# A change to a kernel

A Trainium2 kernel in Tile. Each change is traced through the code before it is run; then its result is given, and at the end why.

## The inputs

From the reference program:

~~~python
D_MODEL = 1024
BATCH = 1
SEQ = 1024
DEPTH = 1
CHUNK = 64
PLE_DIM = 256
HG_HEADS = 4
HG_DK = 128
HG_DV = (D_MODEL // 2) // HG_HEADS
HG_WIDTH = HG_HEADS * HG_DV
ML_HEADS = 4
ML_DV = (D_MODEL // 2) // ML_HEADS
ML_DQK = ML_DV // 2
ML_WIDTH = ML_HEADS * ML_DV
MIX_WIDTH = HG_WIDTH + ML_WIDTH
CONV_K = 4
D_FF = ((8 * D_MODEL + 3 * 256 - 1) // (3 * 256)) * 256
ALPHA = float((2 * DEPTH) ** 0.25)
BETA = float((8 * DEPTH) ** -0.25)
LN_EPS = 1e-5
RMS_EPS = 1e-6
ML_I_BIAS = -2.0
ML_F_BIAS_LO = 3.0
ML_F_BIAS_HI = 6.0
PROJ_SIZES = (
    HG_HEADS * HG_DK,
    HG_HEADS * HG_DK,
    HG_WIDTH,
    HG_WIDTH,
    ML_HEADS * ML_DQK,
    ML_HEADS * ML_DQK,
    ML_WIDTH,
    ML_WIDTH,
    ML_HEADS,
    ML_HEADS,
)
PROJ_WIDTH = sum(PROJ_SIZES)
kernel_name = "hymba_hgrn2_mlstm_deepnorm_block"
_first_inputs = setup_inputs
_narrow_inputs = setup_inputs
~~~

The reference program's inputs, by name, type and shape:

~~~text
x: float32 [1, 1024, 1024]
p: float32 [1, 1, 1024, 256]
w_in: float32 [1, 1024, 3592]
b_in: float32 [1, 3592]
hg_lb_logits: float32 [2, 512]
ml_conv_w: float32 [1, 4, 512]
ml_conv_b: float32 [1, 512]
hg_norm_g: float32 [1, 512]
ml_norm_g: float32 [1, 512]
w_out: float32 [1, 1024, 1024]
ln1_g: float32 [1, 1024]
ln1_b: float32 [1, 1024]
w_ffn_gate: float32 [1, 1024, 2816]
w_ffn_up: float32 [1, 1024, 2816]
w_ffn_down: float32 [1, 2816, 1024]
ln2_g: float32 [1, 1024]
ln2_b: float32 [1, 1024]
ple_w_proj: float32 [1, 256, 1024]
ple_w_gate: float32 [1, 1024, 1024]
ple_b_gate: float32 [1, 1024]
~~~

## The kernel

This version passes the check below.

~~~python
from contextlib import ExitStack
import numpy as np
import concourse.bass as bass
import concourse.tile as tile
from concourse import mybir
from concourse._compat import with_exitstack
F32 = mybir.dt.float32
F32R = mybir.dt.float32r
U8 = mybir.dt.uint8
AF = mybir.ActivationFunctionType
OP = mybir.AluOpType
AX = mybir.AxisListType
PSUM = bass.MemoryType.PSUM
DRAM = bass.MemoryType.DRAM
P = 128
S = 1024
D = 1024
NC = 8
KT = 8
DFF = 2816
NF = DFF // P
HB = 512
LEVELS = (1, 2, 4, 8, 16, 32, 64)
ALPHA = 2.0 ** 0.25
LN_EPS = 1e-5
RMS_EPS = 1e-6
NEG = -1e30
class Ctx:
    pass
@with_exitstack
def block_kernel(ctx, tc, a, out):
    g = Ctx()
    g.tc, g.nc, g.a, g.out = tc, tc.nc, a, out
    nc = tc.nc
    g.act, g.dve, g.pool, g.pe, g.sp = nc.scalar, nc.vector, nc.gpsimd, nc.tensor, nc.sync
    consts = ctx.enter_context(tc.tile_pool(name="consts", bufs=1))
    dram = ctx.enter_context(tc.tile_pool(name="dram", bufs=1, space=DRAM))
    xt = ctx.enter_context(tc.tile_pool(name="xt", bufs=4))
    mp = ctx.enter_context(tc.tile_pool(name="mp", bufs=16))
    g.hv_d = dram.tile([NC, P, 512], F32, name="hv_d")
    g.mv_d = dram.tile([NC, P, 512], F32, name="mv_d")
    g.mq_d = dram.tile([NC, P, 4, P], F32, name="mq_d")
    g.x1_d = dram.tile([NC, P, D], F32, name="x1_d")
    g.pp_d = dram.tile([NC, P, D], F32, name="pp_d")
    g.h_d = dram.tile([NF, P, S], F32, name="h_d")
    def const(name, p_=consts):
        t = p_.tile(list(a[name].shape), F32, name="c_" + name, bufs=1)
        g.sp.dma_start(t, a[name])
        return t
    def big(name):
        return xt.tile([P, KT, HB], F32R, tag="big", bufs=4, name=name)
    def mtile(name):
        return mp.tile([P, HB], F32, tag="m", bufs=16, name=name)
    def split(hi, lo, raw):
        g.act.copy(hi, raw)
        g.dve.tensor_sub(lo, raw, hi.bitcast(F32))
    def mm3(acc, lhs, rhs, first, last):
        (lh, ll), (rh, rl) = lhs, rhs
        g.pe.matmul(acc, lh, rh, start=first, stop=False)
        g.pe.matmul(acc, lh, rl, start=False, stop=False)
        g.pe.matmul(acc, ll, rh, start=False, stop=last)
    def weights(pool_, width, nraw, nhl):
        def wtile(src, n=1024):
            raw = pool_.tile([P, width], F32, name="wraw", bufs=nraw)
            g.sp.dma_start(raw[:, :n], src)
            hi = pool_.tile([P, width], F32R, name="whi", bufs=nhl)
            lo = pool_.tile([P, width], F32R, name="wlo", bufs=nhl)
            split(hi[:, :n], lo[:, :n], raw[:, :n])
            return hi, lo
        return wtile
    def bcast(nm, p_, n=D):
        t = p_.tile([P, n], F32, name="b_" + nm, bufs=1)
        g.sp.dma_start(t, bass.AP(tensor=a[nm].tensor, offset=a[nm].offset, ap=[[0, P], [1, n]]))
        return t
    g.const, g.big, g.mtile, g.split, g.mm3, g.weights, g.bcast = const, big, mtile, split, mm3, weights, bcast
    g.ident = const("ident")
    g.ln1c = const("ln1c")
    g.m8 = consts.tile([P, 8], F32)
    g.dve.memset(g.m8, -0.5)
    def ln_rows(y, p_):
        st = p_.tile([P, 2, 6], F32, name="st6")
        for s in range(2):
            g.dve.bn_stats(st[:, s], y[:, s * HB:(s + 1) * HB])
        mv = p_.tile([P, 2], F32, name="mvs")
        g.dve.bn_aggr(mv, st)
        ve = p_.tile([P, 1], F32, name="ve")
        g.dve.tensor_scalar(ve, mv[:, 1:2], LN_EPS, None, op0=OP.add)
        rs = p_.tile([P, 1], F32, name="rsd")
        g.pool.tensor_tensor(rs, ve, g.m8[:, :1], op=OP.pow)
        g.dve.tensor_scalar(y, y, mv[:, 0:1], rs, op0=OP.subtract, op1=OP.mult)
    g.ln_rows = ln_rows
    g.mix = {}
    with tc.tile_pool(name="wp", bufs=3) as wp:
        g.wp = wp
        g.wtile = weights(wp, 1056, 2, 3)
        with ExitStack() as es:
            mixers(g, es)
        with ExitStack() as es:
            out_proj(g, es)
    with ExitStack() as es:
        ffn_up(g, es)
    with ExitStack() as es:
        ffn_down(g, es)
def mixers(g, es):
    a, act, dve, pool, pe, sp = g.a, g.act, g.dve, g.pool, g.pe, g.sp
    wtile, mm3, split, mtile = g.wtile, g.mm3, g.split, g.mtile
    ident = g.ident
    kc = es.enter_context(g.tc.tile_pool(name="kc", bufs=1))
    mx = es.enter_context(g.tc.tile_pool(name="mx", bufs=2))
    ps = es.enter_context(g.tc.tile_pool(name="psA", bufs=1, space=PSUM))
    def bank(tag, shape, name):
        return ps.tile(shape, F32, tag=tag, bufs={"ft": 2, "hg": 3, "ml": 3}[tag], name=name)
    xh, xl = [], []
    for b in range(2):
        xh.append(g.big("xh"))
        xl.append(g.big("xl"))
    def load_x(k):
        for b in range(2):
            raw = mtile("xraw")
            act.dma_start(raw, a["xT"][:, k, b * HB:(b + 1) * HB])
            split(xh[b][:, k], xl[b][:, k], raw)
    mvg = [wtile(a["wt0"][:, kk], 1056) for kk in range(2)]
    gts = kc.tile([P, NC, 8], F32)
    accs = [bank(("ft", "ft", "hg", "hg", "hg", "ml", "ml", "ml")[t], [P, 512], f"tok{t}") for t in range(NC)]
    def xs(t, k):
        tt = slice((t % 4) * P, (t % 4 + 1) * P)
        return xh[t // 4][:, k, tt], xl[t // 4][:, k, tt]
    def ws(hl, k, n):
        return tuple(w[:, (k % 4) * n:(k % 4 + 1) * n] for w in hl[k // 4])
    for k in range(KT):
        load_x(k)
        for t in range(NC):
            mm3(accs[t][:, :264], xs(t, k), ws(mvg, k, 264), k == 0, k == KT - 1)
    btok = g.bcast("btok", kc, 1032)
    fbias = g.const("fbias", kc)
    lbl = g.const("lbl", kc)
    convw = g.const("convw", kc)
    convb = g.const("convb", kc)
    normg = g.const("normg", kc)
    causal = g.const("causal", kc)
    eye4 = g.const("eye4", kc)
    def stage(nm):
        return mx.tile([P, HB], F32, name="st", bufs=2)
    def put_tok(c, acc, off, n, dst):
        vs = stage("vs")
        dve.tensor_add(vs[:, :n], acc[:, :n], btok[:, off:off + n])
        if n == 264:
            dve.tensor_copy(gts[:, c], vs[:, 256:264])
        act.dma_start(dst, vs[:, 0:256])
    for t in range(NC):
        put_tok(t, accs[t], 0, 264, g.mv_d[t, :, 0:256])
    def tok_group(nm, off, dst, d0):
        hl = [wtile(a[nm][:, kk], 1024) for kk in range(2)]
        for t in range(NC):
            acc = bank("ft", [P, 512], "ft")
            for k in range(KT):
                mm3(acc[:, :256], xs(t, k), ws(hl, k, 256), k == 0, k == KT - 1)
            put_tok(t, acc, off, 256, dst[t, :, d0:d0 + 256])
    def f_tile(i, evac):
        hi, lo = (t[:, :1024].rearrange("p (k f) -> p k f", k=KT) for t in wtile(a["wf"][i]))
        for b in range(2):
            acc = bank("ft", [P, 512], "ft")
            for k in range(KT):
                mm3(acc, (hi[:, k], lo[:, k]), (xh[b][:, k], xl[b][:, k]), k == 0, k == KT - 1)
            evac(b, acc)
    tok_group("wt1", 264, g.mv_d, 256)
    sm = {}
    for nm in ("ab", "en", "u1", "cr", "lf", "ig"):
        sm[nm] = kc.tile([P, NC, 4], F32, name="gp_" + nm)
    z = gts[:, :, 4:8]
    ab, en, u1, cr = sm["ab"], sm["en"], sm["u1"], sm["cr"]
    dve.scalar_tensor_tensor(ab, z, -1.0, z, op0=OP.mult, op1=OP.max)
    act.activation(en, ab, AF.Exp, scale=-1.0)
    dve.tensor_scalar(u1, en, 1.0, None, op0=OP.add)
    act.activation(ab, u1, AF.Ln)
    dve.scalar_tensor_tensor(cr, u1, -1.0, en, op0=OP.add, op1=OP.subtract)
    dve.reciprocal(u1, u1)
    dve.tensor_mul(cr, cr, u1)
    dve.tensor_sub(ab, ab, cr)
    dve.scalar_tensor_tensor(sm["lf"], z, 0.0, ab, op0=OP.min, op1=OP.subtract)
    dve.tensor_copy(sm["ig"], gts[:, :, 0:4])
    nfb = kc.tile([P, 4], F32)
    dve.tensor_scalar(nfb, fbias[:, 0:4], -1.0, None, op0=OP.mult)
    lb = kc.tile([P, 4], F32)
    omlb = kc.tile([P, 4], F32)
    le = kc.tile([P, 4, 2], F32)
    lm = kc.tile([P, 4], F32)
    dve.tensor_max(lm, lbl[:, :, 0], lbl[:, :, 1])
    for r in range(2):
        dve.tensor_sub(le[:, :, r], lbl[:, :, r], lm)
    act.activation(le, le, AF.Exp)
    dve.tensor_add(lm, le[:, :, 0], le[:, :, 1])
    dve.reciprocal(lm, lm)
    dve.tensor_mul(lb, le[:, :, 0], lm)
    dve.tensor_mul(omlb, le[:, :, 1], lm)
    for j in range(4):
        up = mx.tile([P, 3 + S], F32, name="upad", bufs=1)
        dve.memset(up[:, 0:3], 0.0)
        def conv_evac(b, acc):
            act.activation(up[:, 3 + b * HB:3 + (b + 1) * HB], acc, AF.Identity,
                           bias=fbias[:, 8 + j:9 + j], scale=1.0)
            r = stage("st")
            s0 = b * HB
            dve.tensor_scalar(r, up[:, s0:s0 + HB], convw[:, j, 0:1], convb[:, j:j + 1], op0=OP.mult, op1=OP.add)
            for k in range(1, 4):
                dve.scalar_tensor_tensor(r, up[:, s0 + k:s0 + k + HB], convw[:, j, k:k + 1], r,
                                         op0=OP.mult, op1=OP.add)
            act.activation(r, r, AF.Silu)
            act.dma_start(g.mq_d[4 * b:4 * b + 4, :, j].rearrange("c p t -> p c t"),
                          r.rearrange("p (c t) -> p c t", c=4))
        f_tile(8 + j, conv_evac)
    def staged(nm, n=512):
        t = g.wp.tile([P, 1056], F32, name="wraw", bufs=2)
        sp.dma_start(t[:, :n], a[nm].rearrange("p h t -> p (h t)"))
        return t[:, :n].rearrange("p (h t) -> p h t", t=P)
    sel = kc.tile([P, 2, P], F32R)
    selr = staged("sel")
    dve.tensor_copy(sel, selr[:, 0:2])
    lhsD = [kc.tile([P, P], F32R, name=f"lhsD{i}") for i in range(2)]
    wrow = [kc.tile([P, P], F32R, name=f"wrow{i}") for i in range(2)]
    for i in range(2):
        dve.tensor_copy(lhsD[i], selr[:, 2])
        dve.tensor_copy(wrow[i], selr[:, 3])
    ind = staged("ind")
    rhsD = [kc.tile([P, 4, P], F32R, name="rhsD0")] * 2
    dve.tensor_copy(rhsD[0], ind)
    rcol = [kc.tile([64, P], F32, name=f"rcol{i}") for i in range(2)]
    for i in range(2):
        dve.memset(rcol[i], 0.0)
    lvl = kc.tile([P, 7, 256], U8)
    for l0, l1 in ((0, 4), (4, 7)):
        n = (l1 - l0) * 256
        raw = g.wp.tile([P, 1056], F32, name="wraw", bufs=2)
        rv = raw[:, :n].rearrange("p (l t) -> p l t", t=256)
        sp.dma_start(rv, a["lvl"][:, l0:l1])
        dve.tensor_copy(lvl[:, l0:l1], rv)
    ones_row = kc.tile([4, P], F32)
    dve.memset(ones_row, 1.0)
    Cst = kc.tile([P, 2, 129], F32)
    dve.memset(Cst, 0.0)
    mst = [kc.tile([4, 1], F32, name=f"mst{i}") for i in range(2)]
    dve.memset(mst[0], 0.0)
    mixT = g.mix
    for k in (4, 5, 6, 7, 0, 1, 2, 3):
        for b in range(2):
            mixT[k, b] = mtile(f"mix{k}")
    def rms(tag, views, scale_r):
        sq = mx.tile([P, 4, P], F32, name="sq", bufs=1)
        for sl, v in views:
            act.activation(sq[:, sl], v, AF.Square)
        ss = mx.tile([P, 4], F32, name="ss" + tag)
        dve.tensor_reduce(ss, sq, axis=AX.X, op=OP.add)
        if scale_r is not None:
            dve.tensor_mul(ss, ss, scale_r)
            dve.tensor_mul(ss, ss, scale_r)
        dve.tensor_scalar(ss, ss, 1.0 / P, RMS_EPS, op0=OP.mult, op1=OP.add)
        rs = mx.tile([P, 4], F32, name="rs" + tag)
        pool.tensor_tensor(rs, ss, g.m8[:, :4], op=OP.pow)
        if scale_r is not None:
            dve.tensor_mul(rs, rs, scale_r)
        on = mx.tile([P, 4, P], F32, name="on" + tag, bufs=1)
        for sl, v in views:
            n = len(range(4)[sl])
            dve.tensor_mul(on[:, sl], v, rs[:, sl][:, :, None].to_broadcast([P, n, P]))
        return on
    def mlstm(c):
        i = c % 2
        qk = mx.tile([P, 4, P], F32, name="mqk")
        sp.dma_start(qk, g.mq_d[c])
        v = mx.tile([P, 4, 129], F32, name="mv")
        sp.dma_start(v[:, :, 0:P], g.mv_d[c].rearrange("p (h d) -> p h d", h=4))
        dve.memset(v[:, :, P:P + 1], 1.0)
        pg = bank("ml", [P, 2, P], "pg")
        pe.transpose(pg[0:4, 0], sm["ig"][:, c], ident)
        pe.transpose(pg[0:4, 1], sm["lf"][:, c], ident)
        mprev, mnew = mst[i], mst[1 - i]
        def row(nm, dt=F32, bufs=1):
            return mx.tile([4, P], dt, name=nm, bufs=bufs)
        gg = row("g")
        dve.tensor_tensor_scan(gg, ones_row, pg[0:4, 1], 0.0, op0=OP.mult, op1=OP.add)
        ar = row("ar")
        dve.tensor_sub(ar, pg[0:4, 0], gg)
        M = row("M")
        dve.tensor_tensor_scan(M, ar, ar, mprev, op0=OP.max, op1=OP.max)
        dve.tensor_add(mnew, gg[:, P - 1:P], M[:, P - 1:P])
        nme = mx.tile([4, 1], F32, name="nme")
        dve.tensor_scalar(nme, M[:, P - 1:P], -1.0, None, op0=OP.mult)
        mt = row("mt")
        dve.tensor_add(mt, gg, M)
        act.activation(rcol[i][32:36], mt, AF.Exp, scale=-1.0)
        act.activation(rcol[i][0:4], ar, AF.Exp, bias=nme, scale=1.0)
        wi = row("wi")
        act.activation(wi, M, AF.Exp, bias=mprev, scale=-1.0)
        mh = row("mh", F32R)
        dve.tensor_scalar(mh, M, -1.0, None, op0=OP.mult)
        ml = row("ml")
        dve.scalar_tensor_tensor(ml, M, -1.0, mh.bitcast(F32), op0=OP.mult, op1=OP.subtract)
        eb = eye4[0:4, :, None].to_broadcast([4, 4, P])
        dve.tensor_mul(rhsD[i][0:4], mh.bitcast(F32)[:, None, :].to_broadcast([4, 4, P]), eb)
        dve.tensor_mul(rhsD[i][32:36], ml[:, None, :].to_broadcast([4, 4, P]), eb)
        ah = row("ah", F32R)
        dve.tensor_copy(ah, ar)
        dve.tensor_copy(lhsD[i][64:68], ah.bitcast(F32))
        dve.tensor_sub(lhsD[i][96:100], ar, ah.bitcast(F32))
        wh = row("wh", F32R)
        dve.tensor_copy(wh, wi)
        dve.tensor_copy(wrow[i][0:4], wh.bitcast(F32))
        dve.tensor_sub(wrow[i][32:36], wi, wh.bitcast(F32))
        pc = bank("ml", [P, 64], "pc")
        pe.transpose(pc, rcol[i], ident[0:64, 0:64])
        cols = mx.tile([P, 64], F32, name="cols")
        act.copy(cols, pc)
        pw = bank("ml", [P, 2, P], "pw")
        for p in range(2):
            pe.matmul(pw[:, p], sel[:, p], wrow[i], start=True, stop=True)
        qw = mx.tile([P, 2, P], F32, name="qw", bufs=1)
        dve.scalar_tensor_tensor(qw, qk[:, 0:2], 0.125, pw, op0=OP.mult, op1=OP.mult)
        wold = mx.tile([P, 2], F32, name="wold")
        dve.tensor_copy(wold, pw[:, :, P - 1])
        pd = bank("ml", [P, 4, P], "pd")
        pe.matmul(pd, lhsD[i], rhsD[i], start=True, stop=True)
        E = mx.tile([P, 4, P], F32, name="E")
        dve.tensor_tensor(E, pd, causal[:, None, :].to_broadcast([P, 4, P]), op=OP.min)
        act.activation(E, E, AF.Exp)
        for q in range(2):
            pr = slice(64 * q, 64 * q + 64)
            pq = bank("ml", [P, 2, P], "pq")
            for p in range(2):
                pe.matmul(pq[:, p], qk[pr, 2 + p], qk[pr, p], start=True, stop=True)
            Eq = E[:, q::2]
            dve.scalar_tensor_tensor(Eq, pq, 0.125, Eq, op0=OP.mult, op1=OP.mult)
        pk = bank("ml", [P, 2, P], "pk")
        for p in range(2):
            pe.transpose(pk[:, p], qk[:, 2 + p], ident)
        kws = mx.tile([P, 4, 64], F32, name="kws", bufs=1)
        dve.tensor_mul(kws, pk.rearrange("p a (b d) -> p (a b) d", b=2),
                       cols[:, 0:4, None].to_broadcast([P, 4, 64]))
        views = []
        den = mx.tile([P, 4], F32, name="den")
        for q in range(2):
            pr = slice(64 * q, 64 * q + 64)
            pn = bank("ml", [P, 2, 129], "pn")
            for p in range(2):
                pe.matmul(pn[:, p], E[:, 2 * p + q], v[:, 2 * p + q], start=True, stop=c == 0)
                if c:
                    pe.matmul(pn[:, p], qw[pr, p], Cst[pr, p], start=False, stop=True)
            dn = den[:, q::2]
            dve.tensor_max(dn, pn[:, :, P], cols[:, 32 + q:36:2])
            dve.scalar_tensor_tensor(dn, pn[:, :, P], -1.0, dn, op0=OP.mult, op1=OP.max)
            views.append((slice(q, 4, 2), pn[:, :, 0:P]))
        dve.reciprocal(den, den)
        if c < NC - 1:
            pst = bank("ml", [P, 2, 129], "pst")
            for h in range(4):
                pe.matmul(pst[64 * (h % 2):64 * (h % 2) + 64, h // 2], kws[:, h], v[:, h], start=True, stop=True)
            for p in range(2):
                dve.scalar_tensor_tensor(Cst[:, p], Cst[:, p], wold[:, p:p + 1], pst[:, p], op0=OP.mult, op1=OP.add)
        on = rms("m", views, den)
        pt = bank("ml", [P, 4, P], "pt")
        for h in range(4):
            pe.transpose(pt[:, h], on[:, h], ident)
        tt = slice((c % 4) * P, (c % 4 + 1) * P)
        for h in range(4):
            act.copy(mixT[4 + h, c // 4][:, tt], pt[:, h])
    for c in range(NC):
        mlstm(c)
    def hf_tile(h):
        r = []
        def evac(b, acc):
            f = mx.tile([P, HB], F32, name="f")
            k = mx.tile([P, HB], F32, name="k")
            act.activation(f, acc, AF.Sigmoid, bias=fbias[:, h:h + 1], scale=1.0)
            act.activation(k, acc, AF.Sigmoid, bias=nfb[:, h:h + 1], scale=-1.0)
            dve.tensor_scalar(f, f, omlb[:, h:h + 1], lb[:, h:h + 1], op0=OP.mult, op1=OP.add)
            dve.tensor_scalar(k, k, omlb[:, h:h + 1], None, op0=OP.mult)
            r.append((f, k))
        f_tile(h, evac)
        return r
    def hq_tile(h):
        r = []
        def evac(b, acc):
            q = mx.tile([P, HB], F32, name="q")
            act.activation(q, acc, AF.Silu, bias=fbias[:, 4 + h:5 + h], scale=1.0)
            r.append(q)
        f_tile(4 + h, evac)
        return r
    state = {}
    def hgrn(h, b, q, k, f):
        v = mx.tile([P, 4, P], F32, name="hv")
        sp.dma_start(v, g.hv_d[4 * b:4 * b + 4, :, h * P:(h + 1) * P].rearrange("c p d -> p c d"))
        q, k, f = (t.rearrange("p (c t) -> p c t", c=4) for t in (q, k, f))
        A = mx.tile([P, 4, P], F32, name="A")
        pd = bank("hg", [P, 4, P], "sc")
        for c in range(4):
            pe.matmul(pd[:, c], k[:, c], q[:, c], start=True, stop=True)
        dve.tensor_mul(A, pd, ident[:, None, :].to_broadcast([P, 4, P]))
        dve.tensor_mul(q, q, f)
        tot = f.rearrange("p c t -> p (c t)")
        for li, L in enumerate(LEVELS):
            pd = bank("hg", [P, 4, P], "sc")
            n = 2 * L
            if L == 64:
                for c in range(4):
                    pe.matmul(pd[0:64, c, 0:64], k[:, c, 0:64], q[:, c, 64:128], start=True, stop=True)
                act.copy(A[0:64, :, 64:128], pd[0:64, :, 0:64])
            else:
                for c in range(4):
                    pe.matmul(pd[:, c], k[:, c], q[:, c], start=True, stop=True)
                vw = lambda t: t.rearrange("p h (b n) -> p (h b) n", n=n)[:, :, L:n]
                dve.copy_predicated(vw(A), lvl[:, li].rearrange("p (b l) -> p b l", l=L), vw(pd))
            nb = 256 // L
            tv = tot.rearrange("p (b two) -> p b two", two=2)
            qv = q.rearrange("p h (b n) -> p (h b) n", n=n)[:, :, L:n]
            kv = k.rearrange("p h (b n) -> p (h b) n", n=n)[:, :, 0:L]
            dve.tensor_mul(qv, qv, tv[:, :, 0:1].to_broadcast([P, nb, L]))
            dve.tensor_mul(kv, kv, tv[:, :, 1:2].to_broadcast([P, nb, L]))
            nt = mx.tile([P, nb], F32, name=f"tot{L}", bufs=1 if L < 64 else 2)
            dve.tensor_mul(nt, tv[:, :, 0], tv[:, :, 1])
            tot = nt
        pk = bank("hg", [P, 4, P], "pkt")
        for c in range(4):
            pe.transpose(pk[:, c], k[:, c], ident)
        kt = mx.tile([P, 4, P], F32, name="kt", bufs=1)
        act.copy(kt, pk)
        pst = bank("hg", [P, 4, P], "hst")
        for c in range(4):
            pe.matmul(pst[:, c], kt[:, c], v[:, c], start=True, stop=True)
        Sn = mx.tile([P, 4, P], F32, name="Sn", bufs=2)
        for c in range(4):
            prev = Sn[:, c - 1] if c else state.get(h)
            if prev is None:
                dve.tensor_copy(Sn[:, c], pst[:, c])
            else:
                dve.scalar_tensor_tensor(Sn[:, c], prev, tot[:, c:c + 1], pst[:, c], op0=OP.mult, op1=OP.add)
        po = bank("hg", [P, 4, P], "po")
        for c in range(4):
            prev = Sn[:, c - 1] if c else state.get(h)
            pe.matmul(po[:, c], A[:, c], v[:, c], start=True, stop=prev is None)
            if prev is not None:
                pe.matmul(po[:, c], q[:, c], prev, start=False, stop=True)
        state[h] = Sn[:, 3]
        on = rms("h", [(slice(0, 4), po)], None)
        pt = bank("hg", [P, 4, P], "pt")
        for c in range(4):
            pe.transpose(pt[:, c], on[:, c], ident)
        act.copy(mixT[h, b], pt.rearrange("p c t -> p (c t)"))
    def head(h):
        fk = hf_tile(h)
        qs = hq_tile(h)
        for b in range(2):
            hgrn(h, b, qs[b], fk[b][1], fk[b][0])
    for hp in range(2):
        tok_group(f"wt{2 + hp}", 520 + 256 * hp, g.hv_d, 256 * hp)
        head(2 * hp)
        head(2 * hp + 1)
    for j in (4, 5, 6, 7, 0, 1, 2, 3):
        def gate_evac(b, acc):
            r = stage("st")
            act.activation(r, acc, AF.Silu if j < 4 else AF.Sigmoid, bias=fbias[:, 12 + j:13 + j], scale=1.0)
            m = mixT[j, b]
            dve.scalar_tensor_tensor(m, m, normg[:, j:j + 1], r, op0=OP.mult, op1=OP.mult)
        f_tile(12 + j, gate_evac)
KORD = (4, 5, 6, 7, 0, 1, 2, 3)
def out_proj(g, es):
    a, act, dve, pool, pe, sp = g.a, g.act, g.dve, g.pool, g.pe, g.sp
    wtile, mm3, split = g.wtile, g.mm3, g.split
    lnp = es.enter_context(g.tc.tile_pool(name="lnp", bufs=2))
    ps = es.enter_context(g.tc.tile_pool(name="psB", bufs=1, space=PSUM))
    ln1g, ln1b = g.bcast("ln1g", lnp), g.bcast("ln1b", lnp)
    g.x1T = {}
    def acc_bank(name):
        return ps.tile([P, 512], F32, tag="wo", bufs=6, name=name)
    def w_out(b):
        mh, ml = g.big("mixh"), g.big("mixl")
        for k in KORD:
            split(mh[:, k], ml[:, k], g.mix[k, b])
        ys = [lnp.tile([P, D], F32, name="y", bufs=5) for _ in range(4)]
        for t in range(4):
            act.dma_start(ys[t], a["x"][(4 * b + t) * P:(4 * b + t + 1) * P])
        for s in range(2):
            accs = [acc_bank(f"wo{t}") for t in range(4)]
            for i, k in enumerate(KORD):
                if i % 2 == 0:
                    hi, lo = wtile(a["wo"][s, k // 2])
                ks = slice((k % 2) * HB, (k % 2 + 1) * HB)
                for t in range(4):
                    tt = slice(t * P, (t + 1) * P)
                    mm3(accs[t], (mh[:, k, tt], ml[:, k, tt]), (hi[:, ks], lo[:, ks]), i == 0, i == KT - 1)
            for t in range(4):
                hs = slice(s * HB, (s + 1) * HB)
                dve.scalar_tensor_tensor(ys[t][:, hs], ys[t][:, hs], ALPHA, accs[t], op0=OP.mult, op1=OP.add)
        for t in range(4):
            g.ln_rows(ys[t], lnp)
        for k in range(KT):
            pt = ps.tile([P, 4, P], F32, tag="pt", bufs=2, name="pt")
            for t in range(4):
                pe.transpose(pt[:, t], ys[t][:, k * P:(k + 1) * P], g.ident)
            g.x1T[k, b] = g.mtile(f"x1T{k}")
            act.activation(g.x1T[k, b], pt.rearrange("p c t -> p (c t)"), AF.Identity,
                           bias=g.ln1c[:, 1, k:k + 1], scale=g.ln1c[:, 0, k:k + 1])
        for t in range(4):
            dve.tensor_mul(ys[t], ys[t], ln1g)
            dve.tensor_add(ys[t], ys[t], ln1b)
            act.dma_start(g.x1_d[4 * b + t], ys[t])
    for b in range(2):
        w_out(b)
    wpp = [wtile(a["wpp"][s]) for s in range(2)]
    for b in range(2):
        ph, pl = (t[:, :1024].rearrange("p (k t) -> p k t", k=2) for t in wtile(a["pT"][b]))
        for t in range(4):
            tt = slice(t * P, (t + 1) * P)
            for s in range(2):
                pp = acc_bank("pp")
                for k in range(2):
                    ks = slice(k * HB, (k + 1) * HB)
                    mm3(pp, (ph[:, k, tt], pl[:, k, tt]), tuple(w[:, ks] for w in wpp[s]), k == 0, k == 1)
                r = lnp.tile([P, HB], F32, name="ppo")
                act.copy(r, pp)
                act.dma_start(g.pp_d[4 * b + t, :, s * HB:(s + 1) * HB], r)
def ffn_up(g, es):
    a, act, dve, pool, pe, sp = g.a, g.act, g.dve, g.pool, g.pe, g.sp
    cb = es.enter_context(g.tc.tile_pool(name="cb", bufs=3))
    fw = es.enter_context(g.tc.tile_pool(name="fw", bufs=4))
    ps = es.enter_context(g.tc.tile_pool(name="psC", bufs=2, space=PSUM))
    x = g.x1T
    def summed(name):
        return fw.tile([P, HB], F32, tag="ws", bufs=3, name=name)
    def combo(t, terms):
        for k in range(4):
            (k0, b0), op = terms[0], None
            raw = x[k0 + k, b0]
            if len(terms) > 1:
                (k1, b1), op = terms[1]
                raw = summed("xs")
                dve.tensor_tensor(raw, x[k0 + k, b0], x[k1 + k, b1], op=op)
            g.split(t[:, k], t[:, 4 + k], raw)
        return t
    def cbt(name):
        return cb.tile([P, KT, HB], F32R, tag="cb", bufs=3, name=name)
    ADD, SUB = OP.add, OP.subtract
    XA = combo(g.big("XA"), [(0, 0)])
    XB = combo(g.big("XB"), [(0, 0), ((4, 0), ADD)])
    XC = combo(g.big("XC"), [(4, 1)])
    XD = combo(g.big("XD"), [(0, 1), ((4, 1), ADD)])
    XE = combo(cbt("XE"), [(0, 0), ((4, 1), ADD)])
    XF = combo(cbt("XF"), [(0, 1), ((0, 0), SUB)])
    XG = combo(cbt("XG"), [(4, 0), ((4, 1), SUB)])
    def product(name, wa, wb, op, xc):
        raw = wa
        if wb is not None:
            raw = summed("wsum")
            dve.tensor_tensor(raw, wa, wb, op=op)
        hi = fw.tile([P, 4, P], F32R, name="fhi", bufs=8)
        lo = fw.tile([P, 4, P], F32R, name="flo", bufs=8)
        g.split(hi.rearrange("p k f -> p (k f)"), lo.rearrange("p k f -> p (k f)"), raw)
        acc = ps.tile([P, HB], F32, tag="q", bufs=8, name=name)
        for k in range(4):
            g.mm3(acc, (hi[:, k], lo[:, k]), (xc[:, k], xc[:, 4 + k]), k == 0, k == 3)
        return acc
    def keep(acc, name):
        t = fw.tile([P, HB], F32, tag="S", bufs=3, name=name)
        act.copy(t, acc)
        return t
    for f in range(NF):
        G = fw.tile([P, 1024], F32, name="wG", bufs=2)
        sp.dma_start(G, a["wg"][f])
        U = fw.tile([P, 1024], F32, name="wU", bufs=2)
        sp.dma_start(U, a["wu"][f])
        g0, g1, u0, u1 = G[:, 0:HB], G[:, HB:], U[:, 0:HB], U[:, HB:]
        s3 = keep(product("m3", u0, u1, SUB, XA), "s3")
        m5 = product("m5", u1, None, None, XB)
        c12 = g.mtile("c12")
        dve.tensor_add(c12, m5, s3)
        s2 = keep(product("m2", g0, None, None, XD), "s2")
        d = g.mtile("d")
        pool.tensor_sub(d, s3, s2)
        m4 = product("m4", g1, g0, SUB, XC)
        c21 = g.mtile("c21")
        dve.tensor_add(c21, m4, s2)
        sil1 = g.mtile("sil1")
        act.activation(sil1, c21, AF.Silu)
        s1 = keep(product("m1", g0, u1, ADD, XE), "s1")
        pool.tensor_add(d, d, s1)
        w = g.mtile("w")
        pool.tensor_sub(w, c21, c12)
        dve.tensor_add(w, w, d)
        m6 = product("m6", g0, u0, ADD, XF)
        h1 = g.mtile("h1")
        dve.tensor_add(h1, m6, d)
        dve.tensor_mul(h1, h1, sil1)
        act.dma_start(g.h_d[f, :, HB:], h1)
        m7 = product("m7", g1, u1, ADD, XG)
        sil0 = g.mtile("sil0")
        dve.tensor_add(sil0, m7, w)
        act.activation(sil0, sil0, AF.Silu)
        dve.tensor_mul(sil0, sil0, c12)
        act.dma_start(g.h_d[f, :, 0:HB], sil0)
def ffn_down(g, es):
    a, act, dve, pool, pe, sp = g.a, g.act, g.dve, g.pool, g.pe, g.sp
    mm3, split = g.mm3, g.split
    wd = es.enter_context(g.tc.tile_pool(name="wd", bufs=3))
    fp = es.enter_context(g.tc.tile_pool(name="fp", bufs=2))
    ps = es.enter_context(g.tc.tile_pool(name="psD", bufs=1, space=PSUM))
    wtile = g.weights(wd, 1024, 3, 3)
    ln2g, ln2b, pleb = (g.bcast(n, fp) for n in ("ln2g", "ln2b", "pleb"))
    def acc_bank(name):
        return ps.tile([P, 512], F32, tag="dn", bufs=6, name=name)
    def down(b):
        ys = [fp.tile([P, D], F32, name="y", bufs=8) for _ in range(4)]
        for t in range(4):
            act.dma_start(ys[t], g.x1_d[4 * b + t])
        for s in range(2):
            accs = [acc_bank(f"dn{t}") for t in range(4)]
            for f in range(NF):
                if f % 2 == 0:
                    hi, lo = wtile(a["wd"][s, f // 2])
                ks = slice((f % 2) * HB, (f % 2 + 1) * HB)
                hr = g.mtile("hr")
                sp.dma_start(hr, g.h_d[f, :, b * HB:(b + 1) * HB])
                hh = fp.tile([P, HB], F32R, name="hh", bufs=3)
                hl = fp.tile([P, HB], F32R, name="hl", bufs=3)
                split(hh, hl, hr)
                for t in range(4):
                    tt = slice(t * P, (t + 1) * P)
                    mm3(accs[t], (hh[:, tt], hl[:, tt]), (hi[:, ks], lo[:, ks]), f == 0, f == NF - 1)
            for t in range(4):
                ss = slice(s * HB, (s + 1) * HB)
                dve.scalar_tensor_tensor(ys[t][:, ss], ys[t][:, ss], ALPHA, accs[t], op0=OP.mult, op1=OP.add)
        x2h, x2l = g.big("x2h"), g.big("x2l")
        for t in range(4):
            tt = slice(t * P, (t + 1) * P)
            g.ln_rows(ys[t], fp)
            dve.tensor_mul(ys[t], ys[t], ln2g)
            dve.tensor_add(ys[t], ys[t], ln2b)
            for j in range(2):
                pt = ps.tile([P, 4, P], F32, tag="pt", bufs=2, name="pt")
                for q in range(4):
                    pe.transpose(pt[:, q], ys[t][:, (4 * j + q) * P:(4 * j + q + 1) * P], g.ident)
                js = slice(4 * j, 4 * j + 4)
                split(x2h[:, js, tt], x2l[:, js, tt], pt)
        return ys, x2h, x2l
    def ple(b, ys, x2h, x2l):
        for s in range(2):
            ss = slice(s * HB, (s + 1) * HB)
            w4 = None
            accs = [acc_bank(f"pg{t}") for t in range(4)]
            for k in range(KT):
                if k % 2 == 0:
                    hi, lo = wtile(a["wpg"][s, k // 2])
                ks = slice((k % 2) * HB, (k % 2 + 1) * HB)
                for t in range(4):
                    tt = slice(t * P, (t + 1) * P)
                    mm3(accs[t], (x2h[:, k, tt], x2l[:, k, tt]), (hi[:, ks], lo[:, ks]), k == 0, k == KT - 1)
            for t in range(4):
                pp = g.mtile("pp")
                sp.dma_start(pp, g.pp_d[4 * b + t, :, ss])
                zg = fp.tile([P, HB], F32, name="zg")
                dve.tensor_add(zg, accs[t], pleb[:, ss])
                act.activation(zg, zg, AF.Sigmoid)
                dve.tensor_mul(zg, zg, pp)
                o = fp.tile([P, HB], F32, name="o")
                dve.tensor_add(o, zg, ys[t][:, ss])
                act.dma_start(g.out[(4 * b + t) * P:(4 * b + t + 1) * P, ss], o)
    parts = [down(b) for b in range(2)]
    for b in range(2):
        ple(b, *parts[b])
def _layout(inputs):
    i = {k: np.asarray(v) for k, v in inputs.items()}
    c = np.ascontiguousarray
    w = i["w_in"][0]
    bi = i["b_in"][0]
    HQ, HF, HV, HG, MQ, MK, MV, MO, GT = 0, 512, 1024, 1536, 2048, 2304, 2560, 3072, 3584
    cols = [HF + 128 * h for h in range(4)] + [HQ + 128 * h for h in range(4)]
    cols += [MQ, MQ + 128, MK, MK + 128]
    cols += [HG + 128 * h for h in range(4)] + [MO + 128 * h for h in range(4)]
    def ftile(m, c0):
        return m[:, c0:c0 + P].reshape(-1, P, P).transpose(1, 0, 2).reshape(P, -1)
    def tokw(m):
        n = m.shape[1]
        return c(m.reshape(2, 4, P, n).transpose(2, 0, 1, 3).reshape(P, 2, 4 * n))
    def halves(m):
        kk = m.shape[0] // 256
        return c(m.reshape(kk, 2, P, 2, HB).transpose(3, 0, 2, 1, 4).reshape(2, kk, P, 2 * HB))
    toks = [np.concatenate([w[:, MV:MV + 256], w[:, GT:GT + 8]], 1)]
    toks += [w[:, o:o + 256] for o in (MV + 256, HV, HV + 256)]
    r = {}
    r["x"] = i["x"][0]
    r["xT"] = c(i["x"][0].T.reshape(KT, P, S).transpose(1, 0, 2))
    r["pT"] = c(i["p"][0, 0].T.reshape(2, P, 2, HB).transpose(2, 1, 0, 3).reshape(2, P, 2 * HB))
    r["wf"] = c(np.stack([ftile(w, k) for k in cols]))
    for n, t in enumerate(toks):
        r[f"wt{n}"] = tokw(t)
    r["btok"] = c(np.concatenate([bi[MV:MV + 256], bi[GT:GT + 8], bi[MV + 256:MV + 512], bi[HV:HV + 512]]))
    r["fbias"] = c(np.stack([bi[k:k + P] for k in cols], 1))
    r["lbl"] = c(i["hg_lb_logits"].reshape(2, 4, P).transpose(2, 1, 0))
    r["convw"] = c(i["ml_conv_w"][0].reshape(4, 4, P).transpose(2, 1, 0))
    r["convb"] = c(i["ml_conv_b"][0].reshape(4, P).T)
    r["normg"] = c(np.concatenate([i["hg_norm_g"][0].reshape(4, P), i["ml_norm_g"][0].reshape(4, P)]).T)
    r["ln1c"] = c(np.stack([i["ln1_g"][0].reshape(KT, P).T, i["ln1_b"][0].reshape(KT, P).T], 1))
    r["wo"] = halves(i["w_out"][0])
    r["wg"] = c(np.stack([ftile(i["w_ffn_gate"][0], f * P) for f in range(NF)]))
    r["wu"] = c(np.stack([ftile(i["w_ffn_up"][0], f * P) for f in range(NF)]))
    r["wd"] = halves(i["w_ffn_down"][0])
    r["wpp"] = halves(i["ple_w_proj"][0])[:, 0]
    r["wpg"] = halves(i["ple_w_gate"][0])
    for nm, k in (("ln1g", "ln1_g"), ("ln1b", "ln1_b"), ("ln2g", "ln2_g"), ("ln2b", "ln2_b"), ("pleb", "ple_b_gate")):
        r[nm] = c(i[k][0])
    return r
def _shape_constants():
    r = {}
    r["ident"] = np.eye(P, dtype=np.float32)
    s = np.arange(P)
    lvl = np.zeros((P, 7, 4, 64), np.float32)
    for li, L in enumerate(LEVELS):
        tsec = s[(s // L) % 2 == 1]
        m = (s[:, None] // (2 * L) == tsec[None] // (2 * L)) & ((s[:, None] // L) % 2 == 0)
        lvl[:, li] = m[:, None, :]
    r["lvl"] = lvl.reshape(P, 7, 256)
    r["causal"] = np.where(s[:, None] <= s[None], 0.0, NEG).astype(np.float32)
    eye4 = np.zeros((P, 4), np.float32)
    eye4[:4] = np.eye(4)
    r["eye4"] = eye4
    sel = np.zeros((P, 4, P), np.float32)
    for p in range(2):
        for q in range(2):
            for base in (0, 32):
                sel[base + 2 * p + q, p, 64 * q:64 * q + 64] = 1.0
    sel[0:4, 2] = 1.0
    sel[32:36, 2] = 1.0
    r["sel"] = sel
    ind = np.zeros((P, 4, P), np.float32)
    for h in range(4):
        ind[64 + h, h] = 1.0
        ind[96 + h, h] = 1.0
    r["ind"] = ind
    return r
def kernel(**inputs):
    import concourse.bacc as bacc
    from concourse.bass_utils import run_bass_kernel_spmd as run
    nc = bacc.Bacc("TRN2", target_bir_lowering=False, num_devices=1)
    arrays = {**_layout(inputs), **_shape_constants()}
    args = {}
    feed = {}
    for name, v in arrays.items():
        v = np.ascontiguousarray(v)
        feed["in_" + name] = v
        args[name] = nc.dram_tensor("in_" + name, v.shape, mybir.dt.from_np(v.dtype), kind="ExternalInput").ap()
    out = nc.dram_tensor("out_0", (S, D), F32, kind="ExternalOutput").ap()
    with tile.TileContext(nc) as tc:
        block_kernel(tc, args, out)
    r = run(nc, [feed], core_ids=[0])
    return r.results[0]["out_0"].reshape(1, S, D)
~~~

## The check

Each version is built for the chip and then run in the instruction-level simulator with its race detector on. The run must end, and the outputs must be finite and agree with the reference within bounds. A version can fail by a data race, a semaphore race, a deadlock, NaN or inf, wrong values, a read of memory that it has not written, or a refusal by the build. The simulator fills memory that was never written with NaN and refuses most reads of bytes that still belong to an earlier tile. Tile gives a tile its slot at its first write; tiles of one tag take their slots in the order in which the code first writes them, while other ready work may be reordered; a deadlock over slots is found when the kernel is built.

## Change 1, to the kernel above

~~~diff
--- before.py
+++ after.py
@@ -63,8 +63,8 @@
         def wtile(src, n=1024):
             raw = pool_.tile([P, width], F32, name="wraw", bufs=nraw)
             g.sp.dma_start(raw[:, :n], src)
-            hi = pool_.tile([P, width], F32R, name="whi", bufs=nhl)
-            lo = pool_.tile([P, width], F32R, name="wlo", bufs=nhl)
+            hl = pool_.tile([P, 2, width], F32R, name="whl", bufs=nhl)
+            hi, lo = hl[:, 0], hl[:, 1]
             split(hi[:, :n], lo[:, :n], raw[:, :n])
             return hi, lo
         return wtile
@@ -90,7 +90,7 @@
         g.dve.tensor_scalar(y, y, mv[:, 0:1], rs, op0=OP.subtract, op1=OP.mult)
     g.ln_rows = ln_rows
     g.mix = {}
-    with tc.tile_pool(name="wp", bufs=3) as wp:
+    with tc.tile_pool(reuse_waits="tile", name="wp", bufs=3) as wp:
         g.wp = wp
         g.wtile = weights(wp, 1056, 2, 3)
         with ExitStack() as es:
@@ -105,11 +105,11 @@
     a, act, dve, pool, pe, sp = g.a, g.act, g.dve, g.pool, g.pe, g.sp
     wtile, mm3, split, mtile = g.wtile, g.mm3, g.split, g.mtile
     ident = g.ident
-    kc = es.enter_context(g.tc.tile_pool(name="kc", bufs=1))
-    mx = es.enter_context(g.tc.tile_pool(name="mx", bufs=2))
-    ps = es.enter_context(g.tc.tile_pool(name="psA", bufs=1, space=PSUM))
+    kc = es.enter_context(g.tc.tile_pool(reuse_waits="tile", name="kc", bufs=1))
+    mx = es.enter_context(g.tc.tile_pool(reuse_waits="tile", name="mx", bufs=2))
+    ps = es.enter_context(g.tc.tile_pool(reuse_waits="tile", name="psA", bufs=1, space=PSUM))
     def bank(tag, shape, name):
-        return ps.tile(shape, F32, tag=tag, bufs={"ft": 2, "hg": 3, "ml": 3}[tag], name=name)
+        return ps.tile(shape, F32, tag=tag, bufs={"ft": 2, "gt": 1, "hg": 3, "ml": 2}[tag], name=name)
     xh, xl = [], []
     for b in range(2):
         xh.append(g.big("xh"))
@@ -121,7 +121,7 @@
             split(xh[b][:, k], xl[b][:, k], raw)
     mvg = [wtile(a["wt0"][:, kk], 1056) for kk in range(2)]
     gts = kc.tile([P, NC, 8], F32)
-    accs = [bank(("ft", "ft", "hg", "hg", "hg", "ml", "ml", "ml")[t], [P, 512], f"tok{t}") for t in range(NC)]
+    accs = [bank(("ft", "ft", "gt", "hg", "hg", "hg", "ml", "ml")[t], [P, 512], f"tok{t}") for t in range(NC)]
     def xs(t, k):
         tt = slice((t % 4) * P, (t % 4 + 1) * P)
         return xh[t // 4][:, k, tt], xl[t // 4][:, k, tt]
@@ -131,7 +131,11 @@
         load_x(k)
         for t in range(NC):
             mm3(accs[t][:, :264], xs(t, k), ws(mvg, k, 264), k == 0, k == KT - 1)
-    btok = g.bcast("btok", kc, 1032)
+    btok = kc.tile([P, 520], F32)
+    def load_btok(off, n):
+        src = a["btok"]
+        sp.dma_start(btok[:, :n], bass.AP(tensor=src.tensor, offset=src.offset + off, ap=[[0, P], [1, n]]))
+    load_btok(0, 520)
     fbias = g.const("fbias", kc)
     lbl = g.const("lbl", kc)
     convw = g.const("convw", kc)
@@ -156,10 +160,10 @@
             for k in range(KT):
                 mm3(acc[:, :256], xs(t, k), ws(hl, k, 256), k == 0, k == KT - 1)
             put_tok(t, acc, off, 256, dst[t, :, d0:d0 + 256])
-    def f_tile(i, evac):
+    def f_tile(i, evac, tag="ft"):
         hi, lo = (t[:, :1024].rearrange("p (k f) -> p k f", k=KT) for t in wtile(a["wf"][i]))
         for b in range(2):
-            acc = bank("ft", [P, 512], "ft")
+            acc = bank(tag, [P, 512], tag)
             for k in range(KT):
                 mm3(acc, (hi[:, k], lo[:, k]), (xh[b][:, k], xl[b][:, k]), k == 0, k == KT - 1)
             evac(b, acc)
@@ -193,17 +197,18 @@
     dve.reciprocal(lm, lm)
     dve.tensor_mul(lb, le[:, :, 0], lm)
     dve.tensor_mul(omlb, le[:, :, 1], lm)
+    up = kc.tile([P, 3 + HB], F32, name="upad")
     for j in range(4):
-        up = mx.tile([P, 3 + S], F32, name="upad", bufs=1)
-        dve.memset(up[:, 0:3], 0.0)
         def conv_evac(b, acc):
-            act.activation(up[:, 3 + b * HB:3 + (b + 1) * HB], acc, AF.Identity,
-                           bias=fbias[:, 8 + j:9 + j], scale=1.0)
+            if b == 0:
+                dve.memset(up[:, 0:3], 0.0)
+            else:
+                dve.tensor_copy(up[:, 0:3], up[:, HB:HB + 3])
+            act.activation(up[:, 3:3 + HB], acc, AF.Identity, bias=fbias[:, 8 + j:9 + j], scale=1.0)
             r = stage("st")
-            s0 = b * HB
-            dve.tensor_scalar(r, up[:, s0:s0 + HB], convw[:, j, 0:1], convb[:, j:j + 1], op0=OP.mult, op1=OP.add)
+            dve.tensor_scalar(r, up[:, 0:HB], convw[:, j, 0:1], convb[:, j:j + 1], op0=OP.mult, op1=OP.add)
             for k in range(1, 4):
-                dve.scalar_tensor_tensor(r, up[:, s0 + k:s0 + k + HB], convw[:, j, k:k + 1], r,
+                dve.scalar_tensor_tensor(r, up[:, k:k + HB], convw[:, j, k:k + 1], r,
                                          op0=OP.mult, op1=OP.add)
             act.activation(r, r, AF.Silu)
             act.dma_start(g.mq_d[4 * b:4 * b + 4, :, j].rearrange("c p t -> p c t"),
@@ -368,7 +373,7 @@
         r = []
         def evac(b, acc):
             f = mx.tile([P, HB], F32, name="f")
-            k = mx.tile([P, HB], F32, name="k")
+            k = mx.tile([P, HB], F32, name="k", bufs=3)
             act.activation(f, acc, AF.Sigmoid, bias=fbias[:, h:h + 1], scale=1.0)
             act.activation(k, acc, AF.Sigmoid, bias=nfb[:, h:h + 1], scale=-1.0)
             dve.tensor_scalar(f, f, omlb[:, h:h + 1], lb[:, h:h + 1], op0=OP.mult, op1=OP.add)
@@ -379,7 +384,7 @@
     def hq_tile(h):
         r = []
         def evac(b, acc):
-            q = mx.tile([P, HB], F32, name="q")
+            q = mx.tile([P, HB], F32, name="q", bufs=3)
             act.activation(q, acc, AF.Silu, bias=fbias[:, 4 + h:5 + h], scale=1.0)
             r.append(q)
         f_tile(4 + h, evac)
@@ -449,32 +454,48 @@
         qs = hq_tile(h)
         for b in range(2):
             hgrn(h, b, qs[b], fk[b][1], fk[b][0])
+    load_btok(520, 512)
     for hp in range(2):
-        tok_group(f"wt{2 + hp}", 520 + 256 * hp, g.hv_d, 256 * hp)
+        tok_group(f"wt{2 + hp}", 256 * hp, g.hv_d, 256 * hp)
         head(2 * hp)
         head(2 * hp + 1)
+    for s in range(2):
+        pw = wtile(a["wpp"][s])
+        for b in range(2):
+            ph, pl = (t[:, :1024].rearrange("p (k t) -> p k t", k=2) for t in wtile(a["pT"][b]))
+            for t in range(4):
+                tt = slice(t * P, (t + 1) * P)
+                pp = bank("gt", [P, 512], "pp")
+                for k in range(2):
+                    ks = slice(k * HB, (k + 1) * HB)
+                    mm3(pp, (ph[:, k, tt], pl[:, k, tt]), tuple(w[:, ks] for w in pw), k == 0, k == 1)
+                r = stage("ppo")
+                act.copy(r, pp)
+                act.dma_start(g.pp_d[4 * b + t, :, s * HB:(s + 1) * HB], r)
     for j in (4, 5, 6, 7, 0, 1, 2, 3):
         def gate_evac(b, acc):
             r = stage("st")
             act.activation(r, acc, AF.Silu if j < 4 else AF.Sigmoid, bias=fbias[:, 12 + j:13 + j], scale=1.0)
             m = mixT[j, b]
             dve.scalar_tensor_tensor(m, m, normg[:, j:j + 1], r, op0=OP.mult, op1=OP.mult)
-        f_tile(12 + j, gate_evac)
+        f_tile(12 + j, gate_evac, "gt")
 KORD = (4, 5, 6, 7, 0, 1, 2, 3)
 def out_proj(g, es):
     a, act, dve, pool, pe, sp = g.a, g.act, g.dve, g.pool, g.pe, g.sp
     wtile, mm3, split = g.wtile, g.mm3, g.split
-    lnp = es.enter_context(g.tc.tile_pool(name="lnp", bufs=2))
-    ps = es.enter_context(g.tc.tile_pool(name="psB", bufs=1, space=PSUM))
-    ln1g, ln1b = g.bcast("ln1g", lnp), g.bcast("ln1b", lnp)
+    lnp = es.enter_context(g.tc.tile_pool(reuse_waits="tile", name="lnp", bufs=2))
+    ps = es.enter_context(g.tc.tile_pool(reuse_waits="tile", name="psB", bufs=1, space=PSUM))
     g.x1T = {}
     def acc_bank(name):
         return ps.tile([P, 512], F32, tag="wo", bufs=6, name=name)
+    mixhl = []
+    for b in range(2):
+        mixhl.append((g.big("mixh"), g.big("mixl")))
+        for k in KORD:
+            split(mixhl[b][0][:, k], mixhl[b][1][:, k], g.mix[k, b])
     def w_out(b):
-        mh, ml = g.big("mixh"), g.big("mixl")
-        for k in KORD:
-            split(mh[:, k], ml[:, k], g.mix[k, b])
-        ys = [lnp.tile([P, D], F32, name="y", bufs=5) for _ in range(4)]
+        mh, ml = mixhl[b]
+        ys = [lnp.tile([P, D], F32, name="y", bufs=4) for _ in range(4)]
         for t in range(4):
             act.dma_start(ys[t], a["x"][(4 * b + t) * P:(4 * b + t + 1) * P])
         for s in range(2):
@@ -499,52 +520,39 @@
             act.activation(g.x1T[k, b], pt.rearrange("p c t -> p (c t)"), AF.Identity,
                            bias=g.ln1c[:, 1, k:k + 1], scale=g.ln1c[:, 0, k:k + 1])
         for t in range(4):
-            dve.tensor_mul(ys[t], ys[t], ln1g)
-            dve.tensor_add(ys[t], ys[t], ln1b)
             act.dma_start(g.x1_d[4 * b + t], ys[t])
-    for b in range(2):
-        w_out(b)
-    wpp = [wtile(a["wpp"][s]) for s in range(2)]
-    for b in range(2):
-        ph, pl = (t[:, :1024].rearrange("p (k t) -> p k t", k=2) for t in wtile(a["pT"][b]))
-        for t in range(4):
-            tt = slice(t * P, (t + 1) * P)
-            for s in range(2):
-                pp = acc_bank("pp")
-                for k in range(2):
-                    ks = slice(k * HB, (k + 1) * HB)
-                    mm3(pp, (ph[:, k, tt], pl[:, k, tt]), tuple(w[:, ks] for w in wpp[s]), k == 0, k == 1)
-                r = lnp.tile([P, HB], F32, name="ppo")
-                act.copy(r, pp)
-                act.dma_start(g.pp_d[4 * b + t, :, s * HB:(s + 1) * HB], r)
+    w_out(0)
+    g.XA = x_combo(g, g.big("XA"), [(0, 0)], dve)
+    g.XB = x_combo(g, g.big("XB"), [(0, 0), ((4, 0), OP.add)], dve)
+    w_out(1)
+def x_combo(g, t, terms, eng):
+    for k in range(4):
+        k0, b0 = terms[0]
+        raw = g.x1T[k0 + k, b0]
+        if len(terms) > 1:
+            (k1, b1), op = terms[1]
+            raw = g.mtile("xs")
+            eng.tensor_tensor(raw, g.x1T[k0 + k, b0], g.x1T[k1 + k, b1], op=op)
+        g.split(t[:, k], t[:, 4 + k], raw)
+    return t
 def ffn_up(g, es):
     a, act, dve, pool, pe, sp = g.a, g.act, g.dve, g.pool, g.pe, g.sp
-    cb = es.enter_context(g.tc.tile_pool(name="cb", bufs=3))
-    fw = es.enter_context(g.tc.tile_pool(name="fw", bufs=4))
-    ps = es.enter_context(g.tc.tile_pool(name="psC", bufs=2, space=PSUM))
-    x = g.x1T
+    cb = es.enter_context(g.tc.tile_pool(reuse_waits="tile", name="cb", bufs=3))
+    fs = es.enter_context(g.tc.tile_pool(reuse_waits="tile", name="fs", bufs=3))
+    fw = es.enter_context(g.tc.tile_pool(reuse_waits="tile", name="fw", bufs=4))
+    ps = es.enter_context(g.tc.tile_pool(reuse_waits="tile", name="psC", bufs=2, space=PSUM))
     def summed(name):
         return fw.tile([P, HB], F32, tag="ws", bufs=3, name=name)
-    def combo(t, terms):
-        for k in range(4):
-            (k0, b0), op = terms[0], None
-            raw = x[k0 + k, b0]
-            if len(terms) > 1:
-                (k1, b1), op = terms[1]
-                raw = summed("xs")
-                dve.tensor_tensor(raw, x[k0 + k, b0], x[k1 + k, b1], op=op)
-            g.split(t[:, k], t[:, 4 + k], raw)
-        return t
+    combo = lambda t, terms, eng: x_combo(g, t, terms, eng)
     def cbt(name):
         return cb.tile([P, KT, HB], F32R, tag="cb", bufs=3, name=name)
     ADD, SUB = OP.add, OP.subtract
-    XA = combo(g.big("XA"), [(0, 0)])
-    XB = combo(g.big("XB"), [(0, 0), ((4, 0), ADD)])
-    XC = combo(g.big("XC"), [(4, 1)])
-    XD = combo(g.big("XD"), [(0, 1), ((4, 1), ADD)])
-    XE = combo(cbt("XE"), [(0, 0), ((4, 1), ADD)])
-    XF = combo(cbt("XF"), [(0, 1), ((0, 0), SUB)])
-    XG = combo(cbt("XG"), [(4, 0), ((4, 1), SUB)])
+    XA, XB = g.XA, g.XB
+    XD = combo(g.big("XD"), [(0, 1), ((4, 1), ADD)], dve)
+    XC = combo(g.big("XC"), [(4, 1)], dve)
+    XE = combo(cbt("XE"), [(0, 0), ((4, 1), ADD)], pool)
+    XF = combo(cbt("XF"), [(0, 1), ((0, 0), SUB)], dve)
+    XG = combo(cbt("XG"), [(4, 0), ((4, 1), SUB)], pool)
     def product(name, wa, wb, op, xc):
         raw = wa
         if wb is not None:
@@ -558,7 +566,7 @@
             g.mm3(acc, (hi[:, k], lo[:, k]), (xc[:, k], xc[:, 4 + k]), k == 0, k == 3)
         return acc
     def keep(acc, name):
-        t = fw.tile([P, HB], F32, tag="S", bufs=3, name=name)
+        t = fs.tile([P, HB], F32, tag="S", bufs=3, name=name)
         act.copy(t, acc)
         return t
     for f in range(NF):
@@ -598,17 +606,22 @@
 def ffn_down(g, es):
     a, act, dve, pool, pe, sp = g.a, g.act, g.dve, g.pool, g.pe, g.sp
     mm3, split = g.mm3, g.split
-    wd = es.enter_context(g.tc.tile_pool(name="wd", bufs=3))
-    fp = es.enter_context(g.tc.tile_pool(name="fp", bufs=2))
-    ps = es.enter_context(g.tc.tile_pool(name="psD", bufs=1, space=PSUM))
+    wd = es.enter_context(g.tc.tile_pool(reuse_waits="tile", name="wd", bufs=3))
+    fp = es.enter_context(g.tc.tile_pool(reuse_waits="tile", name="fp", bufs=2))
+    ps = es.enter_context(g.tc.tile_pool(reuse_waits="tile", name="psD", bufs=1, space=PSUM))
     wtile = g.weights(wd, 1024, 3, 3)
     ln2g, ln2b, pleb = (g.bcast(n, fp) for n in ("ln2g", "ln2b", "pleb"))
+    ln1g, ln1b = (g.bcast(n, fp) for n in ("ln1g", "ln1b"))
+    for r in (ln1g, ln1b):
+        dve.tensor_scalar(r, r, ALPHA, None, op0=OP.mult)
     def acc_bank(name):
         return ps.tile([P, 512], F32, tag="dn", bufs=6, name=name)
     def down(b):
         ys = [fp.tile([P, D], F32, name="y", bufs=8) for _ in range(4)]
         for t in range(4):
             act.dma_start(ys[t], g.x1_d[4 * b + t])
+            dve.tensor_mul(ys[t], ys[t], ln1g)
+            dve.tensor_add(ys[t], ys[t], ln1b)
         for s in range(2):
             accs = [acc_bank(f"dn{t}") for t in range(4)]
             for f in range(NF):
@@ -625,7 +638,7 @@
                     mm3(accs[t], (hh[:, tt], hl[:, tt]), (hi[:, ks], lo[:, ks]), f == 0, f == NF - 1)
             for t in range(4):
                 ss = slice(s * HB, (s + 1) * HB)
-                dve.scalar_tensor_tensor(ys[t][:, ss], ys[t][:, ss], ALPHA, accs[t], op0=OP.mult, op1=OP.add)
+                dve.tensor_add(ys[t][:, ss], ys[t][:, ss], accs[t])
         x2h, x2l = g.big("x2h"), g.big("x2l")
         for t in range(4):
             tt = slice(t * P, (t + 1) * P)
~~~

### Trace

1. The diff, hunk by hunk.
- `wtile`: one tile `whl` [P, 2, width] replaces `whi` and `wlo`, still `nhl` slots.
- Pools gain `reuse_waits="tile"`.
- PSUM tags in `psA`: `gt` 1 is new, `ml` goes from 3 to 2; the `tok` banks are redistributed.
- `btok` shrinks to 520 columns and is loaded twice; token offsets become `256 * hp`.
- `f_tile` takes a tag; the gates use `gt`.
- `up` becomes one [P, 515] tile in `kc` with a carried halo.
- `k` and `q` get 3 slots.
- The `pp` projection moves from `out_proj` into `mixers`.
- `out_proj`: both halves of `mix` are split first, `y` has 4 slots, `ln1g`/`ln1b` leave, and XA and XB are formed between `w_out(0)` and `w_out(1)`.
- `x_combo` takes its `raw` from `g.mtile("xs")`, not `summed("xs")`.
- `ffn_up`: XD before XC, some sums on pool, a new pool `fs`.
- `ffn_down`: the LN1 affine, scaled by ALPHA, is applied after the load.

2. `hl[:, 0], hl[:, 1]`: do the halves overlap? Each is [P, 1056] in its own range. `split` has ACT write `hi` and DVE write `lo` after reading `hi`, through tracked tiles. The byte count is 2 × 4224 = 8448 per slot, the same total as before. Closed.

3. `reuse_waits="tile"`: its implementation is not printed. Nothing is concluded from it.

4. PSUM in `psA`: 2 + 1 + 3 + 2 = 8 banks, the number the Trainium skill's PSUM page gives per partition. The eight accumulators take ft, ft, gt, hg, hg, hg, ml, ml, matching the slots exactly. All eight are live together while `k` runs 0 to 7, and `put_tok` frees them.

5. Do two `ml` slots suffice in `mlstm`? `pg` ends at `ar`; `pc` at `cols`; `pw` at `wold`; `pd` at the `OP.min` into `E`. Each `pq` ends at its own product, and `pk` at `kws`. Then `pn` for q=0 and q=1 fill both slots, and `views` keeps both for `rms`. `pst` is written in the code before `on = rms("m", views, den)`. Does `rms` need `pst`? It reads the `pn` views, `den` and SBUF tiles; `den` comes from `pn` and `cols`. Nothing in it reads `Cst` or `pst`. Ready work may be scheduled ahead, so `rms` runs, both `pn` release, then `pst` and `pt` take the slots. For c=7 there is no `pst`. No cycle.

6. `btok`: the host array is 256 + 8 + 256 + 512 = 1032. The first load covers 0 to 519, for offsets 0 (n=264) and 264 (n=256). The second starts at 520, so `256 * hp` gives 0 and 256, ending at 512. The overwrite is a tracked write after the earlier reads of the same tile. Right values.

7. `up`: b=0 zeroes 0:3 and writes u[0..511] at 3:515. For b=1, `up[:, HB:HB + 3]` is 512:515, holding u[509..511], copied to 0:3 before the activation overwrites 3:515. The ranges do not overlap, and tap k at t reads u[512 + t - 3 + k]. Every j starts by zeroing the halo again. Correct.

8. Moved `pp`: `pw` holds one `whl` slot and each `pT[b]` another, of three. With one `gt` bank, `act.copy(r, pp)` frees it before the next product. Stores go to the same `g.pp_d` rows that `ple` reads. Closed.

9. The LN1 move: before, the result was ALPHA × (n·g + b) + acc. Now `ln1g` and `ln1b` are scaled by ALPHA and `tensor_add` adds `accs[t]`. That is equal, and `x1T` gets its affine from `ln1c` as before.
Space in `ffn_down`, in bytes: xt 65536, mp 32768, wd 12288 + 24576, y 32768, five broadcasts 20480, hh/hl 12288, zg/o 8192, small tiles about 320, consts about 608: total 209824. The usable space on the SBUF page is about 208 KiB. It fits.

10. `big` slots: four mix tiles fill tag `big` after the x tiles release. XA and XB take the slots of `mixh`/`mixl` for b=0, free once `w_out(0)`'s matmuls end. XD and XC take those of b=1. No trouble there.

11. Tag `m`: `mp.tile([P, HB], F32, tag="m", bufs=16, name=name)`, unchanged. By the end of the mix splits all 16 mix tiles are released. Then the order of first writes is:
- `x1T[0..7, 0]`: 8 live.
- `xs` of XB, four, each released by its `split`: back to 8.
- `x1T[0..7, 1]`: 16 live if none of the first eight is finished.
- XD's first `xs`: the seventeenth, if so.
Is any `x1T` finished before that?

12. The remaining readers decide it. `x1T[0..3, 0]` is read by XE `[(0, 0), ((4, 1), ADD)]` and by XF. `x1T[4..7, 0]` is read by XG `[(4, 0), ((4, 1), SUB)]`. `x1T[0..3, 1]` is read by XD and XF. `x1T[4..7, 1]` is read by XD, XC, XE and XG. So all sixteen have a reader in `ffn_up`, and XA and XB release none.

13. Can reordering free a slot? XC is a single term: its `raw` is `x1T` itself, so it can run without a slot, but `x1T[4..7, 1]` still waits for XD, XE and XG. Every other combination starts with `raw = g.mtile("xs")` and `eng.tensor_tensor(raw, ...)`, whose write needs a slot of tag `m`. XD k=0 is the next first write of the tag. It waits for one of sixteen tiles to be released, and each release waits for an instruction that writes an `xs` at or after that one. Pool or DVE makes no difference. The circle is closed on every schedule. The former code drew `xs` from `fw`'s tag `ws`, outside this count.

14. Later places: `fs` with tag `S` keeps three slots, and the products are untouched. The `pool.tensor_tensor` operands for XE and XG are SBUF tiles, legal for that engine.

15. Weighing: steps 2 and 4 to 10 leave no fault. Steps 11 to 13 give a certain one: seventeen tiles are needed at once under a tag of sixteen slots, met at XD's first sum, before any output can be formed. The scheduler should find no instruction able to proceed, so the forecast is a deadlock over slots, reported when the kernel is built.

Verdict before the run: it deadlocks (chance of passing: 4 in 100).

### Result

The version deadlocked.

~~~text
DeadlockException: Deadlock detected!
Tile wG_5879 (needed by I-5880, InstDMACopy from kernel.py::574) is waiting for a slot of tag 'wG' (without tag= or offset=, a tile's tag is its name) of pool 'fw' (bufs=2); all of that tag's slots are held by wG_5559, wG_5719.
Tile wU_5881 (needed by I-5882, InstDMACopy from kernel.py::576) is waiting for a slot of tag 'wU' (without tag= or offset=, a tile's tag is its name) of pool 'fw' (bufs=2); all of that tag's slots are held by wU_5561, wU_5721.
Tile wsum_5695 (needed by I-5696, InstTensorTensor from kernel.py::560) is waiting for a slot of tag 'ws' of pool 'fw' (bufs=3); all of that tag's slots are held by wsum_5624, wsum_5647, wsum_5672.
Tile xs_5323 (needed by I-5324, InstTensorTensor from kernel.py::535) is waiting for a slot of tag 'm' of pool 'mp' (bufs=16); all of that tag's slots are held by x1T0_4870, x1T0_5252, x1T1_4877, x1T1_5259, x1T2_4884, x1T2_5266, x1T3_4891, x1T3_5273, x1T4_4898, x1T4_5280, x1T5_4905, x1T5_5287, x1T6_4912, x1T6_5294, x1T7_4919, x1T7_5301.
Tile fhi_5626 (needed by I-5628, InstTensorCopy from kernel.py::55) is waiting for a slot of tag 'fhi' (without tag= or offset=, a tile's tag is its name) of pool 'fw' (bufs=8); all of that tag's slots are held by fhi_5443, fhi_5466, fhi_5489, fhi_5514, fhi_5537, fhi_5565, fhi_5584, fhi_5603.
If the tiles on a line above must be live at the same time, raise bufs= for their tag or give some of them another tag.
  line 762, in kernel: with tile.TileContext(nc) as tc:
~~~

## Trying a fix

Steps 11 to 13 found it: x1T0 to x1T7 of both halves hold the sixteen 'm' slots, and xs_5323, XD's first sum, is the seventeenth. The wG, wU, ws and fhi lines name tiles of the products behind it. ffn_up's sums need 'ws' slots; XB's may keep 'm'.

~~~diff
--- before.py
+++ after.py
@@ -523,8 +523,8 @@
             act.dma_start(g.x1_d[4 * b + t], ys[t])
     w_out(0)
-    g.XA = x_combo(g, g.big("XA"), [(0, 0)], dve)
-    g.XB = x_combo(g, g.big("XB"), [(0, 0), ((4, 0), OP.add)], dve)
+    g.XA = x_combo(g, g.big("XA"), [(0, 0)], dve, g.mtile)
+    g.XB = x_combo(g, g.big("XB"), [(0, 0), ((4, 0), OP.add)], dve, g.mtile)
     w_out(1)
-def x_combo(g, t, terms, eng):
+def x_combo(g, t, terms, eng, fresh):
     for k in range(4):
         k0, b0 = terms[0]
@@ -532,5 +532,5 @@
         if len(terms) > 1:
             (k1, b1), op = terms[1]
-            raw = g.mtile("xs")
+            raw = fresh("xs")
             eng.tensor_tensor(raw, g.x1T[k0 + k, b0], g.x1T[k1 + k, b1], op=op)
         g.split(t[:, k], t[:, 4 + k], raw)
@@ -544,5 +544,5 @@
     def summed(name):
         return fw.tile([P, HB], F32, tag="ws", bufs=3, name=name)
-    combo = lambda t, terms, eng: x_combo(g, t, terms, eng)
+    combo = lambda t, terms, eng: x_combo(g, t, terms, eng, summed)
     def cbt(name):
         return cb.tile([P, KT, HB], F32R, tag="cb", bufs=3, name=name)
~~~

Each ffn_up sum takes one of three 'ws' slots, written before every wsum and freed by its split, so all combinations finish and release the sixteen x1T tiles. XB's sums meet only eight live tiles in 'm'. No pool grows; ffn_up counts about 209504 bytes against about 208 KiB. The remaining risk is a second fault that the deadlock hid, in ffn_down or at run time, since reuse_waits is not printed. Chance of passing: 88 in 100.

The patched version passed the check.

The run confirms that the build finds a slot for every tile and that the outputs agree with the reference; the patched version was not run on a chip. It cures the fault for the check by removing the slot cycle. It gives up drawing the `ffn_up` sums from tag `m`; they share three `ws` slots with the `wsum` tiles again. Tag `S` of `fs`, with as many slots of that size, is another place, untested.

## Why change 1 failed

The rule comes from the message and the stated slot rule: a tile needs its slot at its first write, and the tag has no free one. A full tag deadlocks when each release in it waits, directly or through other instructions, for the first write that needs that tag's next slot.

Before the change the sums used `summed("xs")`, tag `ws` of `fw`, whose slots `split` releases, so long-lived `x1T` tiles never stood in their way.

On a chip. The build stops while the instructions are being ordered, so no program exists and nothing reaches a chip.

The trace in hindsight. Steps 11 to 13 decided it: the count of live `x1T` tiles, the readers of each, and the circle closed at `XD`'s first `xs`. Steps 11 and 12 hold, and so does the conclusion of step 13. One remark in step 13 is wrong: `XC` needs no slot of tag `m`, but it cannot run ahead. Its tile is the next of tag `big` after `XD`, and `XD`'s first write waits for the seventeenth `m` slot. The circle does not depend on that remark.

Step 3 rested on the unprinted `reuse_waits="tile"` and drew nothing from it. Step 5 relied on ready work moving ahead of `pst`. The failing build does not settle the first for a whole run; its message names no tile waiting for tag `ml`. The patched version keeps both and passed, so under the check neither one fails. The trace named no second fault, and none appeared once the first was gone.

To carry over. When a temporary moves to another tag, count the long-lived tiles of that tag at the temporary's first write, and check whether any of them can be released without an instruction that needs that temporary or a later one.
